# A change to a kernel

A Trainium2 kernel in raw Bass. Each change is traced through the code before it is run; then its result is given, and at the end why.

## The inputs

From the reference program:

~~~python
D_MODEL = 2048
BATCH = 1
SEQ = 256
DEPTH = 1
HEAD_DIM = 128
NSA_HEADS = 8
NSA_KV_HEADS = 2
NSA_GROUP = NSA_HEADS // NSA_KV_HEADS
CMP_BLOCK = 32
CMP_STRIDE = 16
SEL_BLOCK = 64
N_SEL = 16
WINDOW = 512
SEL_QUERY_BLOCK = 64
FORCE_BONUS = 1e4
DSA_HEADS = 8
KV_LATENT = 256
IDX_HEADS = 4
IDX_DIM = 64
DSA_TOPK_MAX = 256
QUERY_BLOCK = 128
GMLP_GROUPS = 8
GMLP_GROUP_DIM = 128
GMLP_WIDTH = GMLP_GROUPS * GMLP_GROUP_DIM
GMLP_CHUNK = 128
N_BRANCHES = 3
BRANCH_WIDTH = D_MODEL // 2
KV_COLS = NSA_KV_HEADS * HEAD_DIM
IN_SPLITS = (NSA_HEADS * HEAD_DIM,
             KV_COLS, KV_COLS,
             KV_COLS, KV_COLS,
             KV_COLS, KV_COLS,
             NSA_HEADS * 3,
             DSA_HEADS * HEAD_DIM,
             KV_LATENT,
             IDX_HEADS * IDX_DIM,
             IDX_DIM,
             IDX_HEADS,
             2 * GMLP_WIDTH,
             N_BRANCHES * D_MODEL)
IN_COLS = sum(IN_SPLITS)
N_GROUPS = 4
EXPERTS_PER_GROUP = 4
~~~

The reference program's inputs, by name, type and shape:

~~~text
x: float32 [1, 256, 2048]
w_in: float32 [1, 2048, 12380]
cmp_w1: float32 [1, 2, 4096, 128]
cmp_w2: float32 [1, 2, 128, 128]
cmp_pe: float32 [1, 2, 32, 128]
w_uk: float32 [1, 8, 256, 128]
w_uv: float32 [1, 8, 256, 128]
kv_norm_g: float32 [1, 256]
gmlp_ln_g: float32 [1, 1024]
gmlp_ln_b: float32 [1, 1024]
gmlp_w_s: float32 [1, 8, 128, 128]
gmlp_b_s: float32 [1, 8, 128]
w_branch: float32 [1, 3, 1024, 2048]
w_out: float32 [1, 2048, 2048]
ln1_g: float32 [1, 2048]
ln1_b: float32 [1, 2048]
router_group_w: float32 [1, 2048, 4]
router_group_b: float32 [1, 4]
router_expert_w: float32 [1, 2048, 16]
router_expert_b: float32 [1, 16]
expert_w_gate: float32 [1, 16, 2048, 512]
expert_w_up: float32 [1, 16, 2048, 512]
expert_w_down: float32 [1, 16, 512, 2048]
ln2_g: float32 [1, 2048]
ln2_b: float32 [1, 2048]
~~~

## The kernel

This version passes the check below. Parts that the changes do not touch are left out, as marked.

~~~python
from contextlib import ExitStack, contextmanager
import numpy as np
import concourse.bass as bass
from concourse import mybir
F32, F32R, I32 = mybir.dt.float32, mybir.dt.float32r, mybir.dt.int32
ALU, ACT, AX = mybir.AluOpType, mybir.ActivationFunctionType, mybir.AxisListType
P = 128
D = 2048
S = 256
T = S // P
KT = D // P
HEADS, KV, HD = 8, 2, 128
GROUP = HEADS // KV
CMP, STRIDE = 32, 16
NC = (S - CMP) // STRIDE + 1
LAT = 256
IH, ID = 4, 64
TOPK = min(256, S // 4)
GG = 8
W = 1024
NB = 3
NG, EG = 4, 4
NE = NG * EG
DE = 512
SLOTS = 64
PASSES = -(-S // SLOTS)
PAIRS = NE // 2
MRAW = 16
MU = 24
ALPHA = 2 ** 0.25
EPS = 1e-5
NEG = -1e30
TAKEN = -3e38
C_QA, C_KC, C_KS, C_KW, C_GN = 0, 1024, 1536, 2048, 2560
C_QB, C_CKV, C_QI, C_KI, C_UV, C_GM = 2584, 3608, 3864, 4120, 4188, 6236
LB = 4
NKI = ID + IH
NGN = HEADS * 3
NSM = NKI + NGN
UNIT = 2048
RAW, SPLIT = 6, 2
QUADS = KT // 4
class Chain:
    def __init__(self, eng, sem):
        self.eng, self.sem, self.n, self.off = eng, sem, 0, 0
    def link(self, ins):
        self.n += 1
        ins.then_inc(self.sem, 1)
        self.eng.wait_ge(self.sem, self.off + self.n)
    @contextmanager
    def loop(self, count, per):
        with self.eng.Fori(0, count) as i:
            n0, off0 = self.n, self.off
            self.off = off0 + i * per
            yield i
            assert self.n - n0 == per, (self.n - n0, per)
            self.off = off0
        self.n = n0 + per * count
def build(nc, A, out):
    offset = [1152]
    made = {}
    def at(name, off, shape, dt=F32):
        return nc.alloc_sbuf_tensor_at(name, shape, dt, offset=off)
    def sb(name, shape, dt=F32):
        size = -(-int(np.prod(shape[1:])) * 4 // 32) * 32
        off = offset[0]
        offset[0] += size
        assert offset[0] <= 229344, (name, offset[0])
        made[name] = off
        return at(name, off, shape, dt)
    with ExitStack() as ctx:
        def sem(name):
            return ctx.enter_context(nc.semaphore(name))
        w_in = A["w_in"][0]
        units = []
        def chunk_units(c0):
            for q in range(QUADS):
                src = w_in[q * 512:(q + 1) * 512, c0:c0 + 512].rearrange("(k p) n -> p k n", p=P)
                units.append((src, 4, 512))
        units.append((w_in[:, C_KI:C_KI + NKI].rearrange("(k p) n -> p k n", p=P), KT, NSM))
        chunks = {"small": (0, 0)}
        def chunk(name, c0):
            chunks[name] = (len(chunks), len(units))
            chunk_units(c0)
# ... lines 85 to 102 left out
        NCH = len(chunks)
        UB = QUADS + 2
        BR = [2, 0, 1]
        U1 = U0 + NB * 4 * UB
        assert UB % RAW == 0 and UB % SPLIT == 0
        def last(name):
            return chunks[name][1] + QUADS - 1
# ... lines 110 to 144 left out
        R, O1, O2 = made["acc"], made["o1"], made["o2"]
        xin = at("xin", R, [P, T, D])
        kcT, vcT = at("kcT", R, [P, KV, S]), at("vcT", R + 2048, [P, KV, S])
        XP = CMP * KV * NC
# ... lines 149 to 170 left out
        cs = at("cs", made["wuk"], [P, 2, LB * P])
        score = at("score", made["sig"], [P, 3 * P])
        rel = at("rel", made["pT"] + 4096, [P, 2, 3 * P])
        top8 = at("top8", made["qst"], [P, T, 8])
        sgn = at("sgn", made["qst"] + 64, [P, T, NGN])
        mhi, mlo = at("mhi", O2, [P, KT, S], F32R), at("mlo", made["qaT"], [P, KT, S], F32R)
        xr = at("xr", made["xlo"], [P, T, D])
        assert made["wuv"] + 2048 == made["khT"] + 8192 and made["sP"] == made["qst"] + 2048
        l1g, l1b = at("l1g", made["khT"], [P, D]), at("l1b", made["qst"], [P, D])
        l2g, l2b = at("l2g", made["khT"], [P, D]), at("l2b", made["qst"], [P, D])
        x1T = at("x1T", O2, [P, KT, S])
        xg, ysb = at("xg", made["qaT"], [P, KT, 2 * SLOTS]), at("ysb", made["qbT"], [P, D])
        places = [O1, O1 + 8192, made["xhi"], made["xhi"] + 8192]
        places += [made["raw"] + (U1 + 10 + j) % RAW * 8192 for j in range(RAW)]
        places += [made["whi"], made["whi"] + 8192, made["wlo"], made["wlo"] + 8192, O2, O2 + 8192]
        mraw = [at(f"mraw{j}", o, [P, UNIT]) for j, o in enumerate(places)]
        small = [made["ksT"], made["pT"]]
        def carve(which, name, shape, dt=F32):
            off = small[which]
            small[which] += -(-int(np.prod(shape[1:])) * 4 // 32) * 32
            return at(name, off, shape, dt)
        hh, hT = carve(0, "hh", [P, DE]), carve(0, "hT", [P, DE // P, 2 * SLOTS])
        hot, cmb = carve(0, "hot", [P, T, 2 * SLOTS]), carve(0, "cmb", [P, T, 2 * SLOTS])
        wsl = carve(0, "wsl", [P, S])
        assert small[0] <= made["ksT"] + 8192
        before, ones = carve(1, "before", [P, P]), carve(1, "ones", [P, P])
        iota64, iota4 = carve(1, "iota64", [P, SLOTS]), carve(1, "iota4", [P, NG])
        wr, br = carve(1, "wr", [P, KT, NG + NE]), carve(1, "br", [P, NG + NE])
        lg, eg = carve(1, "lg", [P, T, NG + NE]), carve(1, "eg", [P, T, NG])
        ohg, oh1, oh2, ein = (carve(1, n, [P, T, 4]) for n in ("ohg", "oh1", "oh2", "ein"))
        ein4 = carve(1, "ein4", [P, T, NG, EG])
        top1, top2, tmin, ed, gp, wt1, wt2 = (carve(1, n, [P, T]) for n in ("top1", "top2", "tmin", "ed", "gp", "wt1", "wt2"))
        sel, comb, pos = (carve(1, n, [P, T, NE]) for n in ("sel", "comb", "pos"))
        cnt, steps_i = carve(1, "cnt", [P, PASSES]), carve(1, "steps_i", [P, 1], I32)
        turns_i = carve(1, "turns_i", [P, 1], I32)
        gb, gbT = carve(1, "gb", [2 * KT, P]), carve(1, "gbT", [P, 2 * KT])
        nmr = carve(1, "nmr", [P, T])
        more_i = carve(1, "more_i", [P, 1], I32)
        assert small[1] <= made["pT"] + 8192
        main = [ctx.enter_context(nc.psum_tensor(f"main{j}", [P, 2, 512], F32)) for j in range(2)]
        att = ctx.enter_context(nc.psum_tensor("att", [P, 4, 512], F32))
        landed = [sem(f"landed{j}") for j in range(RAW)]
        hi_done, lo_done, unit_used = sem("hi_done"), sem("lo_done"), sem("unit_used")
        chunk_out = sem("chunk_out")
        step_free = sem("step_free")
        x_in, x_ps, x_hi, x_lo = sem("x_in"), sem("x_ps"), sem("x_hi"), sem("x_lo")
        gn_in, pe_in, pe_ps, pe_out, w2_in, kvg_in = (sem(n) for n in ("gn_in", "pe_in", "pe_ps", "pe_out", "w2_in", "kvg_in"))
        ws_in, ws_ps, ws_out, ws_ok = sem("ws_in"), sem("ws_ps"), sem("ws_out"), sem("ws_ok")
        late_in = sem("late_in")
        consts = sem("consts")
        pch, ach, dch = sem("pch"), sem("ach"), sem("dch")
        ki_ps, ki_out, ix_ps, ix_sum, ix_mask = (sem(n) for n in ("ki_ps", "ki_out", "ix_ps", "ix_sum", "ix_mask"))
        c_ssq, c_var, c_std, c_norm, c_ps, c_out = (sem(n) for n in ("c_ssq", "c_var", "c_std", "c_norm", "c_ps", "c_out"))
        xp_sum, xp_hi, xp_lo, cs_out, g1_ps, g1_out, cc_ps, cc_out = (sem(n) for n in (
            "xp_sum", "xp_hi", "xp_lo", "cs_out", "g1_ps", "g1_out", "cc_ps", "cc_out"))
        gsig, v_var, v_std, v_nrm, v_ok, mix_ps, mix_u = (sem(n) for n in ("gsig", "v_var", "v_std", "v_nrm", "v_ok", "mix_ps", "mix_u"))
        oc_hi = sem("oc_hi")
        q_st, s_ps, s_max, s_exp, s_scaled, p_ps, p_out, o_ps, o_hi, att_free = (sem(n) for n in (
            "q_st", "s_ps", "s_max", "s_exp", "s_scaled", "p_ps", "p_out", "o_ps", "o_hi", "att_free"))
        uk_in = [sem(f"uk_in{j}") for j in range(4)]
        kv_ps, kh_out, vh_out = sem("kv_ps"), sem("kh_out"), sem("vh_out")
        sig_out = sem("sig_out")
        xr_in, l1_in, out_free = sem("xr_in"), sem("l1_in"), sem("out_free")
        l1_var, l1_std, l1_mul, x1a_ok, x1b_ok, z0_ok, z1_ok, gb_in, gb_ps, gb_out = (sem(n) for n in (
            "l1_var", "l1_std", "l1_mul", "x1a_ok", "x1b_ok", "z0_ok", "z1_ok", "gb_in", "gb_ps", "gb_out"))
        m_ps, m_hi, m_lo = sem("m_ps"), sem("m_hi"), sem("m_lo")
        out_done, out_ok = sem("out_done"), sem("out_ok")
        mlanded = [sem(f"mlanded{j}") for j in range(MRAW)]
        (m_used, t_ps, t_act, t_dve, y_ps, wr_in, br_in, r_ps, sel_ok, moe_const, pos_ps, np_ok, hot_ok, sc_free, sc_ps, xg_ps, xg_out,
         ws_t, wsl_out, h_ok, ht_ps, ht_out, y_out, silu_ok, eg_in, eg_out, ed_in, ed_out, l2_in, l2_var, l2_std) = (sem(n) for n in (
            "m_used", "t_ps", "t_act", "t_dve", "y_ps", "wr_in", "br_in", "r_ps", "sel_ok", "moe_const", "pos_ps", "np_ok", "hot_ok",
            "sc_free", "sc_ps", "xg_ps", "xg_out", "ws_t", "wsl_out", "h_ok", "ht_ps", "ht_out", "y_out", "silu_ok",
            "eg_in", "eg_out", "ed_in", "ed_out", "l2_in", "l2_var", "l2_std"))
        def view(tensor, slot, k, n):
            return tensor[:, slot, 0:k * n].rearrange("p (k n) -> p k n", n=n)
        def expert_unit(r, pair):
            e = pair * 2 + r % 2
            if r < 4 * QUADS:
                q, name = r // 4, ("expert_w_gate", "expert_w_up")[r % 4 // 2]
                rows = A[name][0, bass.ds(e, 1), q * 512:(q + 1) * 512, :]
                return rows.rearrange("a (k p) f -> p (a k) f", p=P)
            kf = (r - 4 * QUADS) // 2
            return A["expert_w_down"][0, bass.ds(e, 1), kf * P:(kf + 1) * P, :].rearrange("a p d -> p a d")
        def moe_loads(sp):
            def load(r, pair, turn):
                slot = r % MRAW
                if turn is not None:
                    sp.wait_ge(m_used, turn)
                dst = mraw[slot][:]
                if r % MU < 4 * QUADS:
                    dst = dst.rearrange("p (k f) -> p k f", f=DE)
                else:
                    dst = dst.unsqueeze(1)
                sp.dma_start(dst, expert_unit(r % MU, pair)).then_inc(mlanded[slot], 16)
            def pair_of(m, r, ahead=0):
                return (m * 2 + r // MU + 2 * ahead + (PAIRS if r % MU >= 4 * QUADS else 0)) % PAIRS
            sp.wait_ge(unit_used, U1)
            for r in range(MRAW):
                if 4 <= r < 4 + RAW:
                    sp.wait_ge(lo_done, U1 + 11 + r - 4)
                if r == 4 + RAW:
                    sp.wait_ge(unit_used, U1 + 4 * QUADS)
                if r == MRAW - 2:
                    sp.wait_ge(r_ps, 1)
                load(r, r // MU, None)
            sp.wait_ge(np_ok, 1)
            more = sp.value_load(more_i[0:1, 0:1], min_val=PAIRS // 2 - 1, max_val=PAIRS // 2 * PASSES - 1)
            with sp.Fori(0, more) as m:
                for r in range(MRAW, 2 * MU):
                    load(r, pair_of(m, r), m * (2 * MU) + r - MRAW + 1)
# ... lines 281 to 284 left out
        def moe_pe(pe):
# ... lines 286 to 317 left out
            def landed_unit(turn, r):
                pe.wait_ge(mlanded[r % MRAW], 16 * (r // MRAW + 1) + turn * (16 * (2 * MU // MRAW)))
            def step(turn, r0, m):
# ... lines 321 to 331 left out
                for q in range(QUADS):
# ... lines 333 to 335 left out
                    for kk in range(4):
                        k = 4 * q + kk
                        for s_ in range(4):
                            a, w = s_ % 2, mraw[(r0 + 4 * q + s_) % MRAW][:, kk * DE:(kk + 1) * DE]
                            half = slice(a * SLOTS, (a + 1) * SLOTS)
                            ins = pe.matmul(main[0][half, s_ // 2, :], xg[:, k, half], w, start=(k == 0),
                                            stop=(k == KT - 1))
# ... lines 343 to 349 left out
                for f in range(DE // P):
                    for a in range(2):
                        landed_unit(turn, r0 + 4 * QUADS + 2 * f + a)
                    for c in range(4):
                        for a in range(2):
                            r = r0 + 4 * QUADS + 2 * f + a
                            half = slice(a * SLOTS, (a + 1) * SLOTS)
                            ins = pe.matmul(att[half, c, :], hT[:, f, half], mraw[r % MRAW][:, c * 512:(c + 1) * 512],
                                            start=(f == 0), stop=(f == DE // P - 1))
# ... lines 359 to 374 left out
        def act_tail(act):
# ... lines 376 to 380 left out
            for h in range(2):
                cols = slice(h * D // 2, (h + 1) * D // 2)
                act.activation(xr[:, 1, cols], xr[:, 1, cols], ACT.Identity, bias=nmr[:, 1:2],
                               scale=rstd[:, 1:2]).then_inc(z1_ok, 1)
            for j in range(0, KT // 2, 2):
# ... lines 386 to 422 left out
        def dve_moe(dve, ch):
# ... lines 424 to 430 left out
            def first_max(dst, x, top):
                link(dve.tensor_reduce(top, x, AX.X, ALU.max))
                link(dve.tensor_tensor(dst, x, top.unsqueeze(2).to_broadcast([P, T, 4]), ALU.is_equal))
                link(dve.tensor_tensor(dst, dst, io4, ALU.mult))
                link(dve.tensor_reduce(tmin[:], dst, AX.X, ALU.min))
                link(dve.tensor_tensor(dst, io4, tmin[:].unsqueeze(2).to_broadcast([P, T, 4]), ALU.is_equal))
# ... lines 437 to 485 left out
            with dve.Fori(0, steps) as m:
                pair = m % PAIRS
                dve.wait_ge(sc_free, 1 + m * 8)
                for t in range(T):
                    for a in range(2):
                        e = bass.ds(pair * 2 + a, 1)
                        half = slice(a * SLOTS, (a + 1) * SLOTS)
                        dve.tensor_scalar(hot[:, t, half], iota64[:], pos[:, t, e], sel[:, t, e], ALU.is_equal, ALU.mult)
                        ins = dve.tensor_scalar(cmb[:, t, half], iota64[:], pos[:, t, e], comb[:, t, e], ALU.is_equal, ALU.mult)
# ... lines 495 to 519 left out
        def dve_tail(dve, link, lo_at, merged):
            def residual(c):
                if c == 0:
                    dve.wait_ge(xr_in, 16)
                dve.wait_ge(unit_used, U1 + (c + 1) * QUADS)
                cols = slice(c * 512, (c + 1) * 512)
                for t in range(T):
                    ins = dve.scalar_tensor_tensor(xr[:, t, cols], xr[:, t, cols], ALPHA, main[(NCH + c) % 2][:, t, :],
                                                   ALU.mult, ALU.add)
                ins.then_inc(out_free, 1)
                dve.wait_ge(out_free, c + 1)
                for t in range(T):
                    ins = dve.bn_stats(bst[:, t, c, :], xr[:, t, cols])
                return ins
            for u in range(U1 + 2, U1 + 16):
                lo_at(u)
                if u == U1 + 2:
                    merged(3)
                if (u - U1 - 2) % QUADS == QUADS - 1:
                    residual((u - U1 - 2) // QUADS)
            ins = residual(3)
            link(ins)
            for t in range(T):
                link(dve.bn_aggr(bag[:, t, :], bst[:, t].rearrange("p a b -> p (a b)")))
                dve.tensor_scalar(bag[:, t, 1:2], bag[:, t, 1:2], EPS, None, ALU.add).then_inc(l1_var, 1)
            for t in (1, 0):
                dve.wait_ge(l1_std, t + 1)
                link(dve.reciprocal(rstd[:, t:t + 1], rstd[:, t:t + 1]))
                if t == 1:
                    dve.scalar_tensor_tensor(nmr[:, 1:2], bag[:, 1, 0:1], -1.0, rstd[:, 1:2], ALU.mult,
                                             ALU.mult).then_inc(l1_mul, 1)
            dve.wait_ge(gb_out, 1)
            for h in range(2):
                cols = slice(h * D // 2, (h + 1) * D // 2)
                dve.tensor_scalar(xr[:, 0, cols], xr[:, 0, cols], bag[:, 0, 0:1], rstd[:, 0:1], ALU.subtract,
                                  ALU.mult).then_inc(z0_ok, 1)
            for j in range(1, KT // 2, 2):
                dve.wait_ge(t_ps, j + 1)
                for k in (2 * j, 2 * j + 1):
                    ins = dve.tensor_scalar(x1T[:, k, :], att[:, j % 4, k % 2 * S:(k % 2 + 1) * S], gbT[:, k:k + 1],
                                            gbT[:, KT + k:KT + k + 1], ALU.mult, ALU.add)
                ins.then_inc(t_dve, 1)
            dve.wait_ge(l1_in, 32)
            link(dve.tensor_tensor(acc[:, 0, :], xr[:, 0, :], l1g[:], ALU.mult))
            dve.tensor_tensor(xr[:, 0, :], acc[:, 0, :], l1b[:], ALU.add).then_inc(x1a_ok, 1)
        block = ctx.enter_context(nc.Block())
        @block.sync
        def _(sp):
            for t in range(T):
                sp.dma_start(xin[:, t, :], A["x"][0, t * P:(t + 1) * P, :]).then_inc(x_in, 16)
            def load(u, slot, src, k, n, turn=None):
                if turn is None:
                    if u >= RAW:
                        sp.wait_ge(lo_done, u - RAW + 1)
                else:
                    sp.wait_ge(lo_done, turn)
                width = src.shape[-1]
                sp.dma_start(view(raw, slot, k, n)[:, :, 0:width], src).then_inc(landed[slot], 16)
            for u, (src, k, n) in enumerate(units):
                load(u, u % RAW, src, k, n)
                if u == 0:
                    sp.dma_start(view(raw, 0, KT, NSM)[:, :, NKI:NSM],
                                 w_in[:, C_GN:C_GN + NGN].rearrange("(k p) n -> p k n", p=P)).then_inc(gn_in, 16)
            for b, n in enumerate(BR):
                with sp.Fori(0, 4) as i:
                    for j in range(UB):
                        u = U0 + b * 4 * UB + j
                        if j < QUADS:
                            src = w_in[j * 512:(j + 1) * 512, bass.ds(C_GM + n * D + i * 512, 512)]
                        else:
                            q = j - QUADS
                            col = (i + 4) % 4 * 512
                            src = A["w_branch"][0, n, q * 512:(q + 1) * 512, bass.ds(col, 512)]
                        load(u, u % RAW, src.rearrange("(k p) n -> p k n", p=P), 4, 512,
                             turn=u - RAW + 1 + i * UB)
            for c in range(4):
                for q in range(QUADS):
                    u = U1 + c * QUADS + q
                    src = A["w_out"][0, q * 512:(q + 1) * 512, c * 512:(c + 1) * 512]
                    load(u, u % RAW, src.rearrange("(k p) n -> p k n", p=P), 4, 512)
            moe_loads(sp)
            for t in range(T):
                sp.wait_ge(out_ok, t + 1)
                sp.dma_start(out[0, t * P:(t + 1) * P, :], acc[:, t, :]).then_inc(out_done, 16)
            sp.wait_ge(out_done, 16 * T)
        @block.gpsimd
        def _(pool):
            ch = Chain(pool, pch)
            ch.link(pool.memset(ident[:], 0.0))
            pool.affine_select(out=ident[:], in_=ident[:], compare_op=ALU.not_equal, fill=1.0, base=0,
                               pattern=[[-1, P]], channel_multiplier=1).then_inc(consts, 1)
            for q in range(T):
                seg = dist[:, q * P:(1 + 2 * q) * P] if q else dist[:, 0:P]
                n = (q + 1) * P
                ch.link(pool.iota(seg, pattern=[[1, n]], base=-q * P, channel_multiplier=-1,
                                  allow_small_or_imprecise_dtypes=True))
                pool.affine_select(out=seg, in_=seg, compare_op=ALU.is_ge, fill=NEG, base=q * P,
                                   pattern=[[-1, n]], channel_multiplier=1).then_inc(consts, 1)
                ch.link(pool.iota(distc[:, q, 0:NC], pattern=[[STRIDE, NC]], base=CMP - 1 - q * P,
                                  channel_multiplier=-1, allow_small_or_imprecise_dtypes=True))
                pool.affine_select(out=distc[:, q, 0:NC], in_=distc[:, q, 0:NC], compare_op=ALU.is_ge, fill=NEG,
                                   base=q * P - CMP + 1, pattern=[[-STRIDE, NC]], channel_multiplier=1).then_inc(consts, 1)
            for h in range(HEADS):
                pool.memset(slopes[:, h:h + 1], 2.0 ** (-8.0 * (h + 1) / HEADS)).then_inc(consts, 1)
            ch.link(pool.memset(rowok[:], 1.0))
            pool.affine_select(out=rowok[:], in_=rowok[:], compare_op=ALU.is_ge, fill=0.0, base=1 - CMP,
                               pattern=[[0, 1]], channel_multiplier=1).then_inc(consts, 1)
            pool.wait_ge(ix_sum, 1)
            for q in range(T):
                seg = score[:, q * P:(1 + 2 * q) * P] if q else score[:, 0:P]
                pool.affine_select(out=seg, in_=seg, compare_op=ALU.is_ge, fill=NEG, base=q * P,
                                   pattern=[[-1, (q + 1) * P]], channel_multiplier=1).then_inc(ix_mask, 1)
            pool.wait_ge(ws_out, 2)
            pool.affine_select(out=wsT[:], in_=wsT[:], compare_op=ALU.is_ge, fill=0.0, base=0,
                               pattern=[[0, GG], [1, P]], channel_multiplier=-1).then_inc(ws_ok, 1)
            pool.wait_ge(late_in, 48)
            for t in range(T):
                pool.wait_ge(v_nrm, t + 1)
                ch.link(pool.tensor_tensor(vt[:, t, :], vt[:, t, :], lng[:], ALU.mult))
                pool.tensor_tensor(vt[:, t, :], vt[:, t, :], lnb[:], ALU.add).then_inc(v_ok, 1)
            pool.wait_ge(l1_var, 1)
            ch.link(pool.memset(before[:], 1.0))
            pool.affine_select(out=before[:], in_=before[:], compare_op=ALU.is_ge, fill=0.0, base=-1,
                               pattern=[[1, P]], channel_multiplier=-1).then_inc(moe_const, 1)
            pool.memset(ones[:], 1.0).then_inc(moe_const, 1)
            pool.iota(iota4[:], pattern=[[1, NG]], base=-8, channel_multiplier=0, allow_small_or_imprecise_dtypes=True)
            pool.iota(iota64[:], pattern=[[1, SLOTS]], base=0, channel_multiplier=0,
                      allow_small_or_imprecise_dtypes=True).then_inc(moe_const, 1)
            pool.wait_ge(l1_in, 32)
            pool.wait_ge(z1_ok, 2)
            ch.link(pool.tensor_tensor(acc[:, 1, :], xr[:, 1, :], l1g[:], ALU.mult))
            pool.wait_ge(t_ps, KT // 2)
            pool.tensor_tensor(xr[:, 1, :], acc[:, 1, :], l1b[:], ALU.add).then_inc(x1b_ok, 1)
        N_CONST = 1 + 2 * T + HEADS + 1
        @block.tensor
        def _(pe):
            pe.wait_ge(consts, 1)
            pe.wait_ge(pe_in, 16)
            pe.transpose(att[:, 0, 0:2 * CMP], pein[:], ident[0:2 * CMP, 0:2 * CMP]).then_inc(pe_ps, 1)
            pe.wait_ge(x_in, 16 * T)
            for j in range(KT // 2):
                if j >= 4:
                    pe.wait_ge(x_lo, j - 3)
                bank = main[j % 4 // 2][:, j % 2, :]
                for kk in range(2):
                    for t in range(T):
                        k = 2 * j + kk
                        ins = pe.transpose(bank[:, (kk * T + t) * P:(kk * T + t + 1) * P],
                                           xin[:, t, k * P:(k + 1) * P], ident[:])
                ins.then_inc(x_ps, 1)
            def mm3(o, ah, al, bh, bl, start, stop, skip=False):
                pe.matmul(o, ah, bh, start=start, stop=False, skip_group_check=skip)
                pe.matmul(o, ah, bl, start=False, stop=False, skip_group_check=skip)
                return pe.matmul(o, al, bh, start=False, stop=stop, skip_group_check=skip)
            def tokens(o, k, t, bh, bl, start, stop, skip=False):
                cols = slice(t * P, (t + 1) * P)
                return mm3(o, xhi[:, k, cols], xlo[:, k, cols], bh, bl, start, stop, skip)
            def features(o, k, wh, wl, start, stop, skip=False):
                return mm3(o, wh, wl, xhi[:, k, :], xlo[:, k, :], start, stop, skip)
            def unit_ready(u):
                pe.wait_ge(lo_done, u + 1)
            def start_chunk(name):
                c = chunks[name][0]
                if c >= 2:
                    pe.wait_ge(chunk_out, c - 1)
                return main[c % 2], chunks[name][1]
            def feature_chunk(name, hook=None):
                ps, u0 = start_chunk(name)
                for q in range(QUADS):
                    u = u0 + q
                    unit_ready(u)
                    wh, wl = view(whi, u % SPLIT, 4, 512), view(wlo, u % SPLIT, 4, 512)
                    for kk in range(4):
                        for m in range(4):
                            k = 4 * q + kk
                            ins = features(ps[:, m // 2, m % 2 * S:(m % 2 + 1) * S], k,
                                           wh[:, kk, m * P:(m + 1) * P], wl[:, kk, m * P:(m + 1) * P],
                                           k == 0 and m % 2 == 0, k == KT - 1, True)
                    ins.then_inc(unit_used, 1)
                    if hook:
                        hook(u)
            def mixed_chunk(name, f0, t0, hook=None):
                ps, u0 = start_chunk(name)
                for q in range(QUADS):
                    u = u0 + q
                    unit_ready(u)
                    wh, wl = view(whi, u % SPLIT, 4, 512), view(wlo, u % SPLIT, 4, 512)
# ... lines 707 to 733 left out
            for k in range(KT):
                if k % 2 == 0:
                    pe.wait_ge(x_lo, k // 2 + 1)
                ins = features(main[0][0:NSM, 0, 0:S], k, wh[:, k, :], wl[:, k, :], k == 0, k == KT - 1)
            ins.then_inc(unit_used, 1)
            def index_key(u):
                if u == last("ckv"):
                    pe.wait_ge(chunk_out, 1)
                    pe.wait_ge(pe_out, 1)
                    for t in range(T):
                        pe.transpose(att[:, 1, t * P:t * P + NSM], smT[0:NSM, t * P:(t + 1) * P], ident[0:NSM, 0:NSM])
                    for j in range(2):
                        ins = pe.matmul(att[j * ID:(j + 1) * ID, 0, 0:S], ident[0:ID, 0:ID], smT[0:ID, :],
                                        start=True, stop=True)
                    ins.then_inc(ki_ps, 1)
            mixed_chunk("ckv", 256, 0, index_key)
            def index_scores(u):
                if u == chunks["kcvc"][1] + 2:
                    pe.wait_ge(ki_out, 1)
                    pe.wait_ge(chunk_out, 2)
                    for h in range(IH):
                        rows = slice(h % 2 * ID, h % 2 * ID + ID)
                        for q in range(T):
                            ins = pe.matmul(att[:, h, q * P:(1 + 2 * q) * P if q else P],
                                            qiT[rows, h // 2, q * P:(q + 1) * P], kiT[rows, 0:(q + 1) * P],
                                            start=(q == 0), stop=True, skip_group_check=True)
                    ins.then_inc(ix_ps, 1)
            feature_chunk("kcvc", index_scores)
            def latent_T(u):
                if u == last("slc"):
                    pe.wait_ge(c_norm, T)
                    pe.wait_ge(ix_sum, 1)
                    for c in range(LAT // P):
                        for t in range(T):
                            ins = pe.transpose(att[:, 2, (c * T + t) * P:(c * T + t + 1) * P],
                                               ctm[:, t, c * P:(c + 1) * P], ident[:])
                    ins.then_inc(c_ps, 1)
            mixed_chunk("slc", 0, 256, latent_T)
            for j, (xh, xl) in enumerate(((xpkh, xpkl), (xpvh, xpvl))):
                pe.wait_ge(xp_lo, j + 1)
                for q in range(2):
# ... lines 775 to 777 left out
                    for l in range(0, 16, LB):
                        cols = slice((q * 16 + l) * KV * NC, (q * 16 + l + LB) * KV * NC)
                        ins = mm3(att[0:LB * KV * NC, 3 - 2 * j, :], xh[:, cols], xl[:, cols],
                                  wh[:, l:l + LB, :].rearrange("p l m -> p (l m)"),
                                  wl[:, l:l + LB, :].rearrange("p l m -> p (l m)"), q == 0 and l == 0,
# ... lines 783 to 814 left out
            def spatial(u):
                if u == last("qb1"):
                    pe.wait_ge(v_ok, T)
                    pe.wait_ge(ws_ok, 1)
                    pe.wait_ge(c_out, 1)
                    pe.wait_ge(cc_out, 2)
                    for g in range(GG):
                        for c in range(T):
                            ins = pe.matmul(att[:, g // 2, (g % 2 * T + c) * P:(g % 2 * T + c + 1) * P],
                                            vt[:, c, g * HD:(g + 1) * HD], wsT[:, g, :], start=True, stop=True,
                                            skip_group_check=True)
                    ins.then_inc(mix_ps, 1)
# ... lines 827 to 829 left out
            def scores(n_done, nsa):
                pe.wait_ge(q_st, n_done)
                for a in range(2):
                    for s_, kT in enumerate((ksT, kwT) if nsa else (khT,)):
                        bank = att[:, 2 * a + s_, :] if nsa else att[:, a, :]
                        for q in range(T):
                            ins = pe.matmul(bank[:, P:3 * P] if q else bank[:, 0:P], qst[:, a, q * P:(q + 1) * P],
                                            kT[:, a, 0:(q + 1) * P], start=(q == 0), stop=True,
                                            skip_group_check=True)
                            if nsa and s_ == 1:
                                ins = pe.matmul(att[:, 2 * a, 3 * P + q * 16:3 * P + q * 16 + NC],
                                                qst[:, a, q * P:(q + 1) * P], kcc[:, a * NC:(a + 1) * NC],
                                                start=False, stop=True, skip_group_check=True)
                ins.then_inc(s_ps, 1)
            def transposes(n_done, nsa):
                pe.wait_ge(s_scaled, n_done)
                for a in range(2):
                    for s_ in range(2 if nsa else 1):
                        seg = 2 * a + s_ if nsa else a
                        for blk in range(3):
                            ins = pe.transpose(att[:, seg, blk * P:(blk + 1) * P], sP[:, seg, blk * P:(blk + 1) * P], ident[:])
                        if nsa:
                            ins = pe.transpose(att[0:NC, seg, 3 * P:4 * P], sC[:, a, s_, 0:NC], ident[:])
                ins.then_inc(p_ps, 1)
            def values(n_done, nsa):
                pe.wait_ge(p_out, n_done)
                for a in range(2):
                    o = att[:, a, 0:S]
                    for s_ in range(2 if nsa else 1):
                        seg = 2 * a + s_ if nsa else a
                        for st in range(T):
                            if nsa:
                                v = (vs, vw)[s_][:, st, a * HD:(a + 1) * HD]
                            else:
                                v = vh[:, a, st, :]
                            ins = pe.matmul(o if st == 0 else o[:, P:S], v,
                                            pT[:, seg, 0:S] if st == 0 else pT[:, seg, S:3 * P],
                                            start=(s_ == 0 and st == 0), stop=not nsa and st == 1,
                                            skip_group_check=True)
                        if nsa:
                            ins = pe.matmul(o[:, s_ * P:(s_ + 1) * P], vcc[0:NC, a, :], pT[0:NC, seg, 3 * P:4 * P],
                                            start=False, stop=(s_ == 1), skip_group_check=True)
                ins.then_inc(o_ps, 1)
# ... lines 873 to 881 left out
                            ins = pe.matmul(att[:, 3, (a * T + st) * HD:(a * T + st + 1) * HD],
                                            cT[:, c, st * P:(st + 1) * P], wuv[:, a, c, :],
                                            start=(a == 0 and st == 0 and c == 0), stop=(c == 1),
                                            skip_group_check=True)
                ins.then_inc(kv_ps, 1)
            def merged(c):
                pe.wait_ge(step_free, 10 + c)
                for j in (2 * c, 2 * c + 1):
                    if j >= 4:
                        pe.wait_ge(m_lo, j - 3)
                    for kk in range(2):
                        for t in range(T):
                            k = 2 * j + kk
                            ins = pe.transpose(att[:, j % 4, (kk * T + t) * P:(kk * T + t + 1) * P],
                                               acc[:, t, k * P:(k + 1) * P], ident[:])
                    ins.then_inc(m_ps, 1)
            def step(b, i):
                ub, it = U0 + b * 4 * UB, 4 * b
                src = (o1, o2, o1)[b]
                g, y = NCH % 2, (NCH + 1) % 2
                for j in range(UB):
                    u = ub + j
                    if j == 0:
                        pe.wait_ge(chunk_out, NCH + it + i)
                    if j == QUADS:
                        pe.wait_ge(step_free, 1 + it + i)
                        if b == 2:
                            pe.wait_ge(att_free, 9)
                    pe.wait_ge(lo_done, u + 1 + i * UB)
                    wh, wl = view(whi, u % SPLIT, 4, 512), view(wlo, u % SPLIT, 4, 512)
                    for kk in range(4):
                        for t in range(T):
                            if j < QUADS:
                                k = 4 * j + kk
                                ins = tokens(main[g][:, t, :], k, t, wh[:, kk, :], wl[:, kk, :], k == 0, k == KT - 1)
                            else:
                                k = 4 * (j - QUADS) + kk
                                cols = slice(t * P, (t + 1) * P)
                                ins = mm3(main[y][:, t, :], src[:, 0, k, cols], src[:, 1, k, cols],
                                          wh[:, kk, :], wl[:, kk, :], k == 0, k == HEADS - 1)
                    ins.then_inc(unit_used, 1)
                    if b == 0:
                        if j == 0:
                            pe.wait_ge(att_free, 1 + i)
                            scores(1 + i, True)
                        if j == 2:
                            transposes(1 + i, True)
                        if j == 4:
                            values(1 + i, True)
                    if b == 1:
                        if j == 0:
                            pe.wait_ge(att_free, 5 + i)
                            latent_kv(i, 1 + i)
                        if j == 1:
                            pe.wait_ge(kh_out, 1 + i)
                            pe.wait_ge(vh_out, 1 + i)
                            scores(5 + i, False)
                        if j == 3:
                            transposes(5 + i, False)
                        if j == 4:
                            values(5 + i, False)
                    if b == 2 and isinstance(i, int) and j < 3:
                        merged(j)
            for b in range(NB):
                with pe.Fori(0, 4 if b < 2 else 3) as i:
                    step(b, i)
            step(2, 3)
            pe.wait_ge(chunk_out, NCH + 12)
            for c in range(4):
                ps = main[(NCH + c) % 2]
                if c >= 2:
                    pe.wait_ge(out_free, c - 1)
                for q in range(QUADS):
                    u = U1 + c * QUADS + q
                    unit_ready(u)
                    if c == 0:
                        pe.wait_ge(m_lo, 2 * q + 2)
                    wh, wl = view(whi, u % SPLIT, 4, 512), view(wlo, u % SPLIT, 4, 512)
                    for kk in range(4):
                        for t in range(T):
                            k = 4 * q + kk
                            cols = slice(t * P, (t + 1) * P)
                            ins = mm3(ps[:, t, :], mhi[:, k, cols], mlo[:, k, cols], wh[:, kk, :], wl[:, kk, :],
                                      k == 0, k == KT - 1)
                    ins.then_inc(unit_used, 1)
                    if u == U1:
                        merged(3)
                    if u == U1 + QUADS:
                        pe.wait_ge(gb_in, 32)
                        pe.wait_ge(m_lo, 8)
                        pe.transpose(att[:, 0, 0:2 * KT], gb[:], ident[0:2 * KT, 0:2 * KT]).then_inc(gb_ps, 1)
            moe_pe(pe)
        @block.scalar
        def _(act):
# ... lines 976 to 981 left out
            def hi(u, slot, turn=None, n=UNIT, wait=None):
                turn = turn if turn is not None else u // RAW
                act.wait_ge(landed[slot], 16 * (turn + 1))
                if wait is not None:
                    act.wait_ge(unit_used, wait)
                act.activation(whi[:, u % SPLIT, 0:n], raw[:, slot, 0:n], ACT.Copy).then_inc(hi_done, 1)
            def hi_at(u):
                if u == 0:
                    act.wait_ge(gn_in, 16)
                hi(u, u % RAW, n=(KT * NSM if u == 0 else UNIT), wait=u - SPLIT + 1 if u >= SPLIT else None)
# ... lines 992 to 1073 left out
            for j in range(KT // 2):
                if j == KT // 2 - 2:
                    hi_at(0)
                act.wait_ge(x_ps, j + 1)
                act.activation(xhi[:, 2 * j:2 * j + 2, :].rearrange("p k s -> p (k s)"),
                               main[j % 4 // 2][:, j % 2, :], ACT.Copy).then_inc(x_hi, 1)
            for u in range(U0):
                if u:
                    hi_at(u)
                if u in after:
                    after[u]()
                extra(u)
            hi_at(U0)
            evacuate("u1")
            hi_at(U0 + 1)
            act.wait_ge(mix_u, 2)
            act.activation(o1[:, 0].rearrange("p h s -> p (h s)"), mixt[:].rearrange("p g s -> p (g s)"),
                           ACT.Copy).then_inc(oc_hi, 1)
            def exps(i, n_done, nsa):
                act.wait_ge(s_max, n_done)
                for a in range(2):
                    for s_ in range(2 if nsa else 1):
                        seg = 2 * a + s_ if nsa else a
                        for q in range(T):
                            x = sP[:, seg, P:3 * P] if q else sP[:, seg, 0:P]
                            r = 4 * q + seg
                            ins = act.activation(x, x, ACT.Exp, bias=mx[:, r:r + 1], accum_out=rs[:, r:r + 1])
                        if nsa:
                            r = 8 + 2 * a + s_
                            ins = act.activation(sC[:, a, s_, 0:NC], sC[:, a, s_, 0:NC], ACT.Exp,
                                                 bias=mx[:, r:r + 1], accum_out=rs[:, r:r + 1])
                ins.then_inc(s_exp, 1)
            def merged(c):
                for j in (2 * c, 2 * c + 1):
                    act.wait_ge(m_ps, j + 1)
                    act.activation(mhi[:, 2 * j:2 * j + 2, :].rearrange("p k s -> p (k s)"), att[:, j % 4, :],
                                   ACT.Copy).then_inc(m_hi, 1)
            def step(b, i):
                if b < 2:
                    for a in range(2):
                        ins = act.activation(qst[:, a, :], (qaT, qbT)[b][:, bass.ds(4 * a + i, 1), :].rearrange("p a s -> p (a s)"),
                                             ACT.Copy)
                    ins.then_inc(q_st, 1)
                if b == 1:
                    for a in range(2):
                        act.dma_start(wuk[:, a], A["w_uk"][0, bass.ds(4 * a + i, 1)].rearrange("a (c p) d -> p (a c) d", p=P)).then_inc(uk_in[2 * a], 16)
                        act.dma_start(wuv[:, a], A["w_uv"][0, bass.ds(4 * a + i, 1)].rearrange("a (c p) d -> p (a c) d", p=P)).then_inc(uk_in[2 * a + 1], 16)
                for j in range(UB):
                    u = U0 + b * 4 * UB + j + 2
                    hi(u, u % RAW, turn=u // RAW + i * (UB // RAW), wait=u - 1 + i * UB)
                    if b == 0:
                        if j == 0:
                            exps(i, 1 + i, True)
                        if j == 2:
                            act.wait_ge(p_ps, 1 + i)
                            act.activation(pT[:, :, 0:3 * P], att[:, :, 0:3 * P], ACT.Copy)
                            act.activation(pT[0:NC, :, 3 * P:4 * P], att[0:NC, :, 3 * P:4 * P],
                                           ACT.Copy).then_inc(p_out, 1)
                    if b == 1:
                        if j == 0:
                            act.wait_ge(kv_ps, 1 + i)
                            act.activation(khT[:].rearrange("p a s -> p (a s)"), att[:, 2, :], ACT.Copy).then_inc(kh_out, 1)
                        if j == 1:
                            exps(i, 5 + i, False)
                        if j == 3:
                            act.wait_ge(p_ps, 5 + i)
                            act.activation(pT[:, 0:2, 0:3 * P], att[:, 0:2, 0:3 * P], ACT.Copy).then_inc(p_out, 1)
                    if b < 2 and j == 4:
                        act.wait_ge(o_ps, 4 * b + 1 + i)
                        for a in range(2):
                            ins = act.activation((o2, o1)[b][:, 0, bass.ds(4 * a + i, 1), :].rearrange("p a s -> p (a s)"),
                                                 att[:, a, 0:S], ACT.Copy)
                        ins.then_inc(o_hi, 1)
                    if j == 3:
                        act.wait_ge(step_free, 4 * b + 1 + i)
                        for t in range(T):
                            ins = act.activation(sig[:, t, :], main[NCH % 2][:, t, :], ACT.Sigmoid)
                        ins.then_inc(chunk_out, 1)
                    if b == 2 and isinstance(i, int) and 1 <= j < 4:
                        merged(j - 1)
            for b in range(NB):
                with act.Fori(0, 4 if b < 2 else 3) as i:
                    step(b, i)
            step(2, 3)
            for u in range(U1 + 2, U1 + 16):
                hi_at(u)
                if u == U1 + 2:
                    merged(3)
                    act.dma_start(xr[:], A["x"][0].rearrange("(t p) d -> p t d", p=P)).then_inc(xr_in, 16)
                    act.dma_start(l1g[:], A["ln1_g"].to_broadcast([P, D])).then_inc(l1_in, 16)
                    act.dma_start(l1b[:], A["ln1_b"].to_broadcast([P, D])).then_inc(l1_in, 16)
                    act.dma_start(gb[0:KT, :], A["ln1_g"][0].rearrange("(k p) -> k p", p=P)).then_inc(gb_in, 16)
                    act.dma_start(gb[KT:2 * KT, :], A["ln1_b"][0].rearrange("(k p) -> k p", p=P)).then_inc(gb_in, 16)
                    act.dma_start(wr[:, :, 0:NG], A["router_group_w"][0].rearrange("(k p) n -> p k n", p=P)).then_inc(wr_in, 16)
                    act.dma_start(wr[:, :, NG:NG + NE], A["router_expert_w"][0].rearrange("(k p) n -> p k n", p=P)).then_inc(wr_in, 16)
                    act.dma_start(br[:, 0:NG], A["router_group_b"].to_broadcast([P, NG])).then_inc(br_in, 16)
                    act.dma_start(br[:, NG:NG + NE], A["router_expert_b"].to_broadcast([P, NE])).then_inc(br_in, 16)
                if u == U1 + QUADS + 3:
                    act.wait_ge(gb_ps, 1)
# ... lines 1173 to 1175 left out
        def _(dve):
            ch = Chain(dve, dch)
            link = ch.link
            def lo(u, slot, value, n=UNIT):
                dve.wait_ge(hi_done, value)
                dve.tensor_tensor(wlo[:, u % SPLIT, 0:n], raw[:, slot, 0:n], whi[:, u % SPLIT, 0:n].bitcast(F32),
                                  ALU.subtract).then_inc(lo_done, 1)
            def lo_at(u):
                lo(u, u % RAW, u + 1, KT * NSM if u == 0 else UNIT)
            def qseg(tensor, q):
                return tensor[:, P:3 * P] if q else tensor[:, 0:P]
            def top_rounds(n):
                for _ in range(n):
                    for q in range(T):
                        link(dve.max(top8[:, q, :], qseg(score, q)))
                        link(dve.match_replace(qseg(score, q), top8[:, q, :], qseg(score, q), TAKEN))
# ... lines 1192 to 1286 left out
            for j in range(KT // 2):
                if j == KT // 2 - 2:
                    lo_at(0)
                dve.wait_ge(x_hi, j + 1)
                dst = (slice(None), slice(2 * j, 2 * j + 2))
                dve.tensor_tensor(xlo[dst].rearrange("p k s -> p (k s)"), main[j % 4 // 2][:, j % 2, :],
                                  xhi[dst].rearrange("p k s -> p (k s)").bitcast(F32), ALU.subtract).then_inc(x_lo, 1)
            for u in range(U0):
                if u:
# ... lines 1296 to 1346 left out
            def merged(c):
                for j in (2 * c, 2 * c + 1):
                    dve.wait_ge(m_hi, j + 1)
                    dst = (slice(None), slice(2 * j, 2 * j + 2))
                    dve.tensor_tensor(mlo[dst].rearrange("p k s -> p (k s)"), att[:, j % 4, :],
                                      mhi[dst].rearrange("p k s -> p (k s)").bitcast(F32), ALU.subtract).then_inc(m_lo, 1)
# ... lines 1353 to 1392 left out
_INS = ["x", "w_in", "cmp_w1", "cmp_w2", "cmp_pe", "w_uk", "w_uv", "kv_norm_g", "gmlp_ln_g", "gmlp_ln_b", "gmlp_w_s",
        "gmlp_b_s", "w_branch", "w_out", "ln1_g", "ln1_b", "router_group_w", "router_group_b", "router_expert_w",
        "router_expert_b", "expert_w_gate", "expert_w_up", "expert_w_down", "ln2_g", "ln2_b"]
def kernel(**inputs):
# ... lines 1397 to 1402 left out
    for name in _INS:
        a = _np.ascontiguousarray(inputs[name])
        arrays[f"in_{name}_dram"] = a
        args[name] = nc.dram_tensor(f"in_{name}_dram", a.shape, _mybir.dt.from_np(a.dtype), kind="ExternalInput").ap()
    out = nc.dram_tensor("out_dram", (1, S, D), _mybir.dt.float32, kind="ExternalOutput").ap()
# ... lines 1408 to 1411 left out
~~~

## The check

Each version is built for the chip and then run in the instruction-level simulator with its race detector on. The run must end, and the outputs must be finite and agree with the reference within bounds. A version can fail by a data race, a semaphore race, a deadlock, NaN or inf, wrong values, a read of memory that it has not written, or a refusal by the build. The simulator fills memory that was never written with NaN and refuses most reads of bytes that still belong to an earlier tile. The race detector takes semaphore waits and drains, with what follows from them, as order. Queue order serves between TensorE's matmuls and transposes, except in the row-tile case below; on another engine it does not order a compute instruction's write after an earlier compute instruction's read, whatever the distance. It also counts as data races, when nothing orders them, two engines on one PSUM bank and 32-partition quadrant, reads included; two matmuls from different row tiles of one tiling mode into one bank and quadrant; and two Pool instructions in which different Q7 cores both read or both write the same 16 partitions, the cores being counted from each operand's start partition. A wait on an engine's compute instruction covers its earlier compute instructions. Most reads of SBUF or PSUM bytes last written under another tensor's name are refused, padding included.

## Change 1, to the kernel above

~~~diff
--- before.py
+++ after.py
@@ -565,8 +565,11 @@
         block = ctx.enter_context(nc.Block())
         @block.sync
         def _(sp):
-            for t in range(T):
-                sp.dma_start(xin[:, t, :], A["x"][0, t * P:(t + 1) * P, :]).then_inc(x_in, 16)
+            def load_x(q):
+                cols = slice(q * 512, (q + 1) * 512)
+                sp.dma_start(xin[:, :, cols], A["x"][0].rearrange("(t p) d -> p t d", p=P)[:, :, cols]).then_inc(x_in, 16)
+            for q in range(QUADS):
+                load_x(q)
             def load(u, slot, src, k, n, turn=None):
                 if turn is None:
                     if u >= RAW:
@@ -656,8 +659,9 @@
             pe.wait_ge(consts, 1)
             pe.wait_ge(pe_in, 16)
             pe.transpose(att[:, 0, 0:2 * CMP], pein[:], ident[0:2 * CMP, 0:2 * CMP]).then_inc(pe_ps, 1)
-            pe.wait_ge(x_in, 16 * T)
             for j in range(KT // 2):
+                if j % 2 == 0:
+                    pe.wait_ge(x_in, 16 * (j // 2 + 1))
                 if j >= 4:
                     pe.wait_ge(x_lo, j - 3)
                 bank = main[j % 4 // 2][:, j % 2, :]
@@ -924,7 +928,7 @@
                         if j == 0:
                             pe.wait_ge(att_free, 1 + i)
                             scores(1 + i, True)
-                        if j == 2:
+                        if j == 3:
                             transposes(1 + i, True)
                         if j == 4:
                             values(1 + i, True)
@@ -1124,7 +1128,7 @@
                     if b == 0:
                         if j == 0:
                             exps(i, 1 + i, True)
-                        if j == 2:
+                        if j == 3:
                             act.wait_ge(p_ps, 1 + i)
                             act.activation(pT[:, :, 0:3 * P], att[:, :, 0:3 * P], ACT.Copy)
                             act.activation(pT[0:NC, :, 3 * P:4 * P], att[0:NC, :, 3 * P:4 * P],
~~~

### Trace

1. The diff, hunk by hunk.
 - `block.sync`: the two loads of `xin` by token half become four loads by column quarter, through `load_x(q)`. Touched: `xin` ([128, 2, 2048] at R), semaphore `x_in`, the SP queue.
 - `block.tensor`: `pe.wait_ge(x_in, 16 * T)` (32) goes; `pe.wait_ge(x_in, 16 * (j // 2 + 1))` comes at even j. Touched: `x_in`, `xin`, the `main` banks.
 - PE `step`, b == 0: `transposes(1 + i, True)` moves from j == 2 to j == 3. Touched: `att`, `sP`, `sC`, `s_scaled`, `p_ps`.
 - ACT `step`, b == 0: the `p_ps` wait and the two `pT` copies move from j == 2 to j == 3. Touched: `pT`, `att`, `p_ps`, `p_out`.

2. Shapes of the new loads. The destination `xin[:, :, cols]` is [128, 2, 512]. The source `A["x"][0]` is [256, 2048]; `"(t p) d -> p t d"` with p = 128 gives [128, 2, 2048], then 512 columns. The shapes match. The last dimension is a contiguous run of 2 KiB, partitions lie only in dim 0, and the dtype is fp32 on both sides, so no cast is asked of SP. The columns 0–511, 512–1023, 1024–1535 and 1536–2047 cover `xin` once. Under 65,535 descriptors per engine: 128 × 2 runs over 16 engines is 16 each. Legal.

3. Which columns each PE trip reads. `xin[:, t, k * P:(k + 1) * P]` with k = 2j + kk: j = 0 reads columns 0–255, j = 1 reads 256–511, both quarter 0, wait 16. j = 2 and 3 read 512–1023, quarter 1, wait 32. j = 4 and 5 read quarter 2, wait 48. j = 6 and 7 read 1536–2047, quarter 3, wait 64. Total increments: 4 × 16 = 64, so the last wait can be met and no count is short. The index arithmetic is right if 16 always means quarter 0.

4. Does `x_in >= 16` mean that quarter 0 has landed? SP issues:
 `for q in range(QUADS): load_x(q)`
 with each `.then_inc(x_in, 16)`. No `sp.wait_ge` stands between the four. All four can therefore be in flight when PE reaches `pe.wait_ge(x_in, 16)` at j = 0. Each DMA posts +1 per participating SDMA engine; dim 0 is 128 partitions on both sides, so k = 16 engines are used. The Trainium skill's page on DMA states that completion is not FIFO per issuing engine, and that with two DMAs in flight on one semaphore, a wait for 16·(k+1) can pass before DMA k has fully landed, because the later DMA's early engine completions fill the count.
 By hand: engines 0–14 finish quarter 0 (15), engine 0 finishes quarter 1 (16), while engine 15 still owes quarter 0. The wait passes, and the transpose at j = 0 reads partitions 92–95 and 124–127 of columns 0–255 before they are written. The same holds at 32 (quarter 1 against 2 and 3) and 48. Only 64 is unambiguous, since it needs every increment.

5. Does another wait on PE close this? Before j = 0, PE waits `consts` 1 and `pe_in` 16. `pe_in` belongs to the load of `pein`, whose issue line is not printed; the name and its 16 tie it to that one transfer, not to the x quarters. At j = 4 there is `pe.wait_ge(x_lo, j - 3)`, which rests on DVE work after `x_hi`, itself after `x_ps`: that chain comes from PE's own earlier transposes, not from SP's DMAs. The previous code waited 32 = 16 × 2, all increments there were, so either completion order met it only when both had landed. The new waits at 16, 32 and 48 lack that property. Nothing printed orders quarter q + 1's increments after the wait for quarter q.

6. The kernel's printed style elsewhere, as a check on how partial counts are used. `landed[slot]` is one semaphore per raw slot, and reuse of a slot is gated by `sp.wait_ge(lo_done, u - RAW + 1)`, so one transfer at a time is in flight on each. `uk_in` is four semaphores for four loads. `gb_in` and `l1_in` wait 32 for two loads, `late_in` waits 48; all are full counts as far as printed. `x_in` is now an exception, with partial waits of 16, 32 and 48 over four concurrent transfers.

7. Does the later reuse of R keep its order? `kcT` and `vcT` overlay `xin` at R. All `xin` reads end with the j = 7 transposes, which follow the wait for 64. Writers reached through `x_ps` 8 stand after all four loads. No new hazard there.

8. Moved `transposes`. At PE j = 3 the order is: unit 3's matmuls, `unit_used`, then `pe.wait_ge(s_scaled, 1 + i)`, transposes, `p_ps`. At j = 4 PE waits `step_free` 1 + i and `lo_done`, does unit 4, then `values` waits `p_out` 1 + i. ACT at its j = 3: `hi` waits `unit_used` u - 1 + i·UB with u = U0 + 5, thus U0 + 4 units done at i = 0, which PE signals at the end of unit U0 + 3, before the transposes. Next ACT waits `p_ps` 1, copies into `pT`, raises `p_out`, then waits `step_free`, and does the sigmoid with `chunk_out`. PE's transposes need no ACT event after ACT's j = 0 (`s_exp`), save what DVE's `s_scaled` needs.
 Cycle question: does `s_scaled` come before anything DVE does that needs ACT's j = 3? The DVE step body is left out, so it cannot be traced fully. The lo pass for PE's unit 4 needs the hi pass of U0 + 4, at ACT j = 2, before the moved wait; the hi pass for unit 5 is at ACT j = 3 before `p_ps`. No cycle shows in printed lines, and branch 1 has the same j == 3 placement on both engines with the same neighbours.

9. `att` and `pT` after the move. ACT reads all four `att` banks after `p_ps`; PE's next `att` write is `values` at j = 4, behind `p_out` raised on the second copy, and a wait on an engine's compute instruction covers its earlier compute instructions. For i = 1 the next `scores` waits `att_free` 2. Order holds at first, middle and last trips (counts 1, 2 and 4).

10. Weighing. The moved transposes show no fault. The `x_in` change is a fault on the structure alone: waits at 16, 32 and 48 can be met by mixed increments of four unordered DMAs. It is reached at the start of the kernel, before any output. Its consequence would be a read of `xin` not ordered after its write, but the root that the check names is a wait that different increments can meet. The forecast is a semaphore race on `x_in`, with a data race on `xin` as the second possible report.

Verdict before the run: it fails with a semaphore race (chance of passing: 7 in 100).

### Result

The version failed with a semaphore race.

~~~text
SemaphoreRace: PE (I-1123) waits for semaphore $111 x_in >= 16, which can be met by SP (I-185) (incremented it to 16) and also by SP (I-188) (incremented it to 64): on hardware the wait may pass after either.
~~~

## Trying a fix

Step 4 of the trace found this fault. I-185 and I-188 are, by their counts of 16 and 64, the first and fourth `load_x` transfers on `x_in`; either can meet PE's wait for 16. A repair can give each quarter its own count, so every wait names one transfer.

~~~diff
--- before.py
+++ after.py
@@ -214,5 +214,6 @@
         chunk_out = sem("chunk_out")
         step_free = sem("step_free")
-        x_in, x_ps, x_hi, x_lo = sem("x_in"), sem("x_ps"), sem("x_hi"), sem("x_lo")
+        x_in = [sem(f"x_in{q}") for q in range(QUADS)]
+        x_ps, x_hi, x_lo = sem("x_ps"), sem("x_hi"), sem("x_lo")
         gn_in, pe_in, pe_ps, pe_out, w2_in, kvg_in = (sem(n) for n in ("gn_in", "pe_in", "pe_ps", "pe_out", "w2_in", "kvg_in"))
         ws_in, ws_ps, ws_out, ws_ok = sem("ws_in"), sem("ws_ps"), sem("ws_out"), sem("ws_ok")
@@ -568,5 +569,5 @@
             def load_x(q):
                 cols = slice(q * 512, (q + 1) * 512)
-                sp.dma_start(xin[:, :, cols], A["x"][0].rearrange("(t p) d -> p t d", p=P)[:, :, cols]).then_inc(x_in, 16)
+                sp.dma_start(xin[:, :, cols], A["x"][0].rearrange("(t p) d -> p t d", p=P)[:, :, cols]).then_inc(x_in[q], 16)
             for q in range(QUADS):
                 load_x(q)
@@ -662,5 +663,5 @@
             for j in range(KT // 2):
                 if j % 2 == 0:
-                    pe.wait_ge(x_in, 16 * (j // 2 + 1))
+                    pe.wait_ge(x_in[j // 2], 16)
                 if j >= 4:
                     pe.wait_ge(x_lo, j - 3)
~~~

Each semaphore `x_in[q]` now receives one transfer's 16, and PE waits for all of it before reading that quarter at j = 2q, so the other loads cannot meet the wait. Three more semaphores are needed; counting the printed names up from $111 ends near 242, below 256. A left-out user of `x_in` would break the build, which is unlikely. The moved transposes, whose DVE side is left out, remain the other risk, a small one. Chance of passing: 89 in 100.

The patched version passed the check.

The run confirms that one semaphore per quarter removes the race; the patched version was not run on a chip. The patch cures the fault: each wait now names one transfer, and no order is added. The four loads and the early start on each quarter are kept, at the price of three more semaphores. The forecast guessed at left-out users of `x_in`; the build went through. The moved transposes passed together with the patch, not alone.

## Why change 1 failed

The rule that decides the case comes from the message, and the Trainium skill's DMA page agrees: transfers in flight on one semaphore can fill each other's counts, and completion is not FIFO per issuing engine.

The original kernel also put two loads on `x_in`, but `pe.wait_ge(x_in, 16 * T)` waited for the sum of all increments.

A chip would be exposed too: the skill page reports stale partitions on trn2 from this pattern. This kernel was not run on one.

The trace in hindsight. The forecast was right, and by the real cause. Steps 4 and 5 decided it.

Step 8 is false in "PE's transposes need no ACT event after ACT's j = 0": they follow unit U0 + 3's matmuls in branch 0, whose `lo_done` wait needs the hi pass of U0 + 3, done at ACT j = 1. That still precedes ACT's j = 3, so no cycle follows from it.

Step 8 also rested on the left-out DVE step for `s_scaled`. The patched version keeps the moved transposes and copies, so its pass settles that doubt for the check. Step 5 left the `pein` load unseen.

To carry over. When a load is split into several DMAs on one semaphore so that a consumer can start early, give each piece its own semaphore, wait for the full sum, or check that every increment a wait does not count is ordered after that wait or after the increments it counts.
